# A change to a kernel

A Trainium2 kernel in raw Bass. Each change is traced through the code before it is run; then its result is given, and at the end why.

## The inputs

From the reference program:

~~~python
D_MODEL = 2048
BATCH = 1
SEQ = 256
DEPTH = 1
HEAD_DIM = 64
N_HEADS_SWA = 16
N_KV_SWA = 2
N_HEADS_FOX = 16
WINDOW = 128
BLOCK = 128
D_FF = 5632
CONV_WIDTH = 3
EPS = 1e-6
D_SWA = N_HEADS_SWA * HEAD_DIM
D_KV_SWA = N_KV_SWA * HEAD_DIM
D_FOX = N_HEADS_FOX * HEAD_DIM
D_MIX = D_SWA + D_FOX
D_IN = D_SWA + 2 * D_KV_SWA + 3 * D_FOX + N_HEADS_FOX
MIX_WIDTH = D_MODEL
HEAD_DIM_2 = 128
SB_HEADS = 8
SB_WIDTH = SB_HEADS * HEAD_DIM_2
SB_BLOCK = 128
GLA_HEADS = 4
GLA_HEAD_V = HEAD_DIM_2
GLA_HEAD_K = HEAD_DIM_2 // 2
GLA_WIDTH = GLA_HEADS * GLA_HEAD_V
GLA_KEY_WIDTH = GLA_HEADS * GLA_HEAD_K
GLA_GATE_RANK = 16
GLA_GATE_TAU = 16.0
GLA_CHUNK = 64
SGU_GROUPS = 4
SGU_WIDTH = MIX_WIDTH - SB_WIDTH - GLA_WIDTH
SGU_GROUP_DIM = SGU_WIDTH // SGU_GROUPS
SGU_CHUNK = 128
N_MIX_HEADS = MIX_WIDTH // HEAD_DIM_2
N_MEM = 256
XA_HEADS = 4
XA_HEAD_DIM = 128
XA_WIDTH = XA_HEADS * XA_HEAD_DIM
IN_WIDTH = sum(IN_SPLITS)
_drawn_inputs = setup_inputs
def setup_inputs(seed=0):
    out = dict(first_inputs(seed))
    for name, value in second_inputs(seed + 1).items():
        if name != "x":
            out[name + "_2"] = value
    return out
def setup_inputs(seed=0):
    import zlib
    import numpy as np
    out = dict(_drawn_inputs(seed))
    spreads = {}
    factors = {'conv_b': 3.208,
     'norm_mix_2': 5.144,
     'b_gla_gate_2': 7.893,
     'sgu_norm_2': 8.0,
     'b_sgu_2': 6.186,
     'out_norm_2': 8.0,
     'norm_xattn_2': 8.0,
     'norm_mem_2': 8.0,
     'final_norm_2': 2.76}
    for name, (base, spread) in spreads.items():
        noise = np.random.default_rng([zlib.crc32(name.encode()), seed]).standard_normal(out[name].shape)
        drawn = base * np.exp(spread * noise) if base else spread * noise
        out[name] = __import__('jax').numpy.asarray(drawn.astype(out[name].dtype))
    for name, factor in factors.items():
        out[name] = (out[name] * factor).astype(out[name].dtype)
    return out
~~~

## The kernel

This version passes the check below. Parts that the changes do not touch are left out, as marked.

~~~python
from contextlib import ExitStack
import concourse.bass as bass
from concourse import mybir
F32 = mybir.dt.float32
F32R = mybir.dt.float32r
BF16 = mybir.dt.bfloat16
I32 = mybir.dt.int32
ALU = mybir.AluOpType
ACT = mybir.ActivationFunctionType
AX = mybir.AxisListType.X
P = 128
S = 256
NB = S // P
# ... lines 14 to 17 left out
HD = 64
NH = 16
D_SWA = NH * HD
WINDOW = 128
D_FF = 5632
FFT = D_FF // P
# ... lines 24 to 31 left out
SGU_GROUPS = 4
XA_HEADS = 4
WIDE_SCALE = 128 ** -0.5
W = 512
PIECE = 1024
SLOTS = 4
KVF = 272
# ... lines 39 to 52 left out
PAIRS = NH
# ... lines 54 to 65 left out
BSGU_AT = KC * len(GAINS)
GAIN_ROWS = BSGU_AT + SGU_GROUPS
# ... lines 68 to 74 left out
def build(nc, A, out):
    with ExitStack() as ctx:
        def sem(name):
            return ctx.enter_context(nc.semaphore(name))
        def region(specs):
            with ExitStack() as scope:
                return [scope.enter_context(nc.sbuf_tensor(n, shape, dt)) for n, shape, dt in specs]
# ... lines 82 to 88 left out
        tri = keep("tri", [P, P])
        ones = keep("ones", [P, P])
        gains = keep("gains", [P, GAIN_ROWS])
        (conv,) = region([("conv", [P, 4, 2 * FFT], F32)])
        (gate_up,) = region([("gate_up", [33, S], F32)])
        keep("conv_place", [P, 4, 2 * FFT])
        keep("fr_spacer", [P, 8])
        fr_raw = keep("fr_raw", [P, KC, 16])
        fr_both = keep("fr_both", [P, KC, 32], F32R)
        fr_hi, fr_lo = fr_both[:, :, 0:16], fr_both[:, :, 16:32]
        stat = keep("stat", [P, 4 * 64])
        idle = ones[:, :].bitcast(BF16)
        part_sq = keep("part_sq", [P, NB, 8])
        x_row = keep("x_row", [P, S])
        keep("spacer", [P, 16])
        hT_hi, hT_lo = region([("hT_hi", [P, KC, S], F32R), ("hT_lo", [P, KC, S], F32R)])
# ... lines 105 to 120 stand in the diff
        g_hi, g_lo, cv_gate, cv_val, coef = region([
            ("g_hi", [P, FFT, S], F32R), ("g_lo", [P, FFT, S], F32R), ("cv_gate", [P, 4, S], F32),
            ("cv_val", [P, 4, S], F32), ("coef", [P, 2, 4, 4], F32)])
        with ExitStack() as scope:
            def loc(name, shape, dt=F32):
                return scope.enter_context(nc.sbuf_tensor(name, shape, dt))
            mix2 = loc("mix2", [P, NB, D])
            with ExitStack() as inner:
# ... lines 129 to 185 left out
        bank = [ctx.enter_context(nc.psum_tensor(f"bank{i}", [P, 512], F32)) for i in range(4)]
        upper = ctx.enter_context(nc.psum_tensor("upper", [P, 4, 512], F32))
        bank += [upper[:, i, :] for i in range(4)]
        raw_loaded = [sem(f"raw_loaded{i}") for i in range(SLOTS)]
        hi_ready, lo_ready, mm_done = sem("hi_ready"), sem("lo_ready"), sem("mm_done")
        banks_free = sem("banks_free")
        x_loaded = [sem(f"x_loaded{i}") for i in range(4)]
        x_first = sem("x_first")
        f_loaded = [sem(f"f_loaded{i}") for i in range(4)]
        rows_loaded, consts_loaded = sem("rows_loaded"), sem("consts_loaded")
        conv_loaded, conv_T, conv_ready = sem("conv_loaded"), sem("conv_T"), sem("conv_ready")
        fr_loaded, fr_split_hi, fr_split_lo, fr_done = sem("fr_loaded"), sem("fr_split_hi"), sem("fr_split_lo"), sem("fr_done")
        ident_ready, pool_ready, dve_ready = sem("ident_ready"), sem("pool_ready"), sem("dve_ready")
        rows_T, tables_ready, first_row = sem("rows_T"), sem("tables_ready"), sem("first_row")
        k_T, lf_ready, lf_cleared = [sem(n) for n in ("k_T", "lf_ready", "lf_cleared")]
        squares, mean_ready, root_ready, rstd_ready, scaled = (
# ... lines 202 to 207 stand in the diff
            sem(n) for n in ("scores_done", "biased_done", "row_max", "neg_max", "exp_done", "den_done", "recip_done",
                             "probs_T", "probsT_copied", "pv_done", "out_done")]
        gain_loaded, y_scaled, x_added = sem("gain_loaded"), sem("y_scaled"), sem("x_added")
        sq_first, mul_first, sums_ready = sem("sq_first"), sem("mul_first"), sem("sums_ready")
        up_scaled = sem("up_scaled")
        coef_ready, conv_tap2, conv_tap1, gelu_done, glu_done, g_hi_done, g_lo_done = [
            sem(n) for n in ("coef_ready", "conv_tap2", "conv_tap1", "gelu_done", "glu_done", "g_hi_done", "g_lo_done")]
        second_loaded, second_pool, second_dve = sem("second_loaded"), sem("second_pool"), sem("second_dve")
        r_one = sem("r_one")
        row_spread, row_ready = sem("row_spread"), sem("row_ready")
        swa_mean, swa_root, swa_rstd = sem("swa_mean"), sem("swa_root"), sem("swa_rstd")
        r_copied, gate_logits, ga_abs, ga_exp, ga_ln, ga_log, cum_done, b_ready = [
            sem(n) for n in ("r_copied", "gate_logits", "ga_abs", "ga_exp", "ga_ln", "ga_log", "cum_done", "b_ready")]
        cleared, rel_ready, decayed, qk_decayed, level_scores, level_added, gla_out, gla_copied = [
            sem(n) for n in ("cleared", "rel_ready", "decayed", "qk_decayed", "level_scores", "level_added", "gla_out", "gla_copied")]
        z_done, zs_done, zabs_done, zexp_done, zln_done, zmask_done, zmax_done, sp_done, spm_done, inc_done, t_done, a_done, so_done, so_copied = [
            sem(n) for n in ("z_done", "zs_done", "zabs_done", "zexp_done", "zln_done", "zmask_done", "zmax_done", "sp_done",
                             "spm_done", "inc_done", "t_done", "a_done", "so_done", "so_copied")]
        sgu_sq, sgu_mean, sgu_root, sgu_rstd, sgu_vn, sguT_done, sguT_ready, sgu_mixed, sgu_done = [
            sem(n) for n in ("sgu_sq", "sgu_mean", "sgu_root", "sgu_rstd", "sgu_vn", "sguT_done", "sguT_ready", "sgu_mixed", "sgu_done")]
        mem_loaded, hsq_done, hsum_done, hmean, hroot, hrstd, hscaled, hgated = [
            sem(n) for n in ("mem_loaded", "hsq_done", "hsum_done", "hmean", "hroot", "hrstd", "hscaled", "hgated")]
        xs_done, xmax_done, xneg_done, xexp_done, xrecip_done, xnorm_done, xpT_done, xpT_copied, xo_done, xo_hi, xo_lo = [
            sem(n) for n in ("xs_done", "xmax_done", "xneg_done", "xexp_done", "xrecip_done", "xnorm_done", "xpT_done",
                             "xpT_copied", "xo_done", "xo_hi", "xo_lo")]
        x_factors = sem("x_factors")
        stored, x_gained, first_block = sem("stored"), sem("x_gained"), sem("first_block")
        out_act, out_dve = sem("out_act"), sem("out_dve")
# ... lines 236 to 241 left out
        def turned_bank(p):
            return 4 if p == PAIRS - 1 else 6
# ... lines 244 to 270 left out
        def _(sp):
            def load(src, row, kcs, col, w, u, i=None, step=0):
# ... lines 273 to 275 left out
                rows = src[row:row + kcs * P]
# ... lines 277 to 285 left out
            def x_columns(lo, hi, done):
                sp.dma_start(x_tok[:, :, lo:hi], xr[:, :, lo:hi]).then_inc(done, 16)
# ... lines 288 to 297 left out
            def gain(name, lo, n, src):
                r = GAIN_AT[name] + lo
                sp.dma_start(gain_rows[r:r + n, :], src[0].rearrange("(k p) -> k p", p=P)).then_inc(rows_loaded, 16)
# ... lines 301 to 307 left out
            sp.dma_start(gain_rows[BSGU_AT:BSGU_AT + SGU_GROUPS, :], A["b_sgu_2"][0]).then_inc(rows_loaded, 16)
            for j in range(4):
                u = FIRST_PIECE[GROUP["kv_a"][0]] + j
                s = u % SLOTS
                rows = w_in[4 * j * P:4 * (j + 1) * P]
                sp.wait_ge(lo_ready, u - SLOTS + 1)
                dst = wide(raw, s, 4, KVF)
                sp.dma_start(dst[:, :, 0:256], rows[:, KA:KA + 256].rearrange("(k p) n -> p k n", p=P)).then_inc(raw_loaded[s], 16)
                sp.dma_start(dst[:, :, 256:KVF], rows[:, FB:FB + 16].rearrange("(k p) n -> p k n", p=P)).then_inc(f_loaded[j], 16)
# ... lines 317 to 354 left out
            for b in range(NB):
                for c, done in enumerate((out_act, out_dve)):
                    sp.wait_ge(done, b + 1)
                    cols = slice(c * D // 2, (c + 1) * D // 2)
                    sp.dma_start(orr[b][:, cols], mem_tok[:, b, cols]).then_inc(stored, 16)
            sp.wait_ge(stored, 16 * 2 * NB)
        @block.gpsimd
        def _(pool):
            pool.memset(ident[:, :], 0.0).then_inc(ident_ready, 1)
            pool.wait_ge(ident_ready, 1)
            pool.affine_select(out=ident[:, :], in_=ident[:, :], compare_op=ALU.not_equal, fill=1.0, base=0,
# ... lines 366 to 372 stand in the diff
            pool.dma_start(conv_rows[:, 0:3, :], A["conv_w"][0].rearrange("c (t p) -> t c p", p=P)).then_inc(conv_loaded, 16)
# ... lines 374 to 403 stand in the diff
            pool.dma_start(ffn_gain[:, :], A["post_ffn_g"][0].partition_broadcast(P)).then_inc(gain_loaded, 16)
            pool.wait_ge(mm_done, FIRST_PIECE[GROUP["gla_qk"][0]])
            pool.dma_start(gate_up[0:16, :], A["w_gla_gate_up_2"][0]).then_inc(second_loaded, 16)
            pool.dma_start(gate_up[16:32, :], A["w_gla_gate_up_2"][0]).then_inc(second_loaded, 16)
            pool.dma_start(gate_up[32:33, :], A["b_gla_gate_2"][0].rearrange("(a n) -> a n", a=1)).then_inc(second_loaded, 16)
            pool.dma_start(sgu_gain[:, :], A["sgu_norm_2"][0].partition_broadcast(P)).then_inc(second_loaded, 16)
            pool.dma_start(w_sgu[:, :, :], A["w_sgu_2"][0].rearrange("g t s -> t g s")).then_inc(second_loaded, 16)
            pool.memset(rT[:, :], 1.0).then_inc(r_one, 1)
            pool.iota(xor_s[:, :], [[0, P]], base=0, channel_multiplier=1).then_inc(second_pool, 1)
            pool.iota(xor_t[:, :], [[1, P]], base=0, channel_multiplier=0).then_inc(second_pool, 1)
# ... lines 414 to 418 left out
            pool.affine_select(out=sb_neg[:, :], in_=sb_neg[:, :], compare_op=ALU.is_gt, fill=-BIG, base=0,
                               pattern=[[1, P]], channel_multiplier=-1).then_inc(second_pool, 1)
            pool.affine_select(out=sb_one[:, :], in_=sb_one[:, :], compare_op=ALU.is_gt, fill=0.0, base=0,
                               pattern=[[1, P]], channel_multiplier=-1).then_inc(second_pool, 1)
            pool.affine_select(out=tri_neg[:, :], in_=tri_neg[:, :], compare_op=ALU.is_ge, fill=0.0, base=0,
                               pattern=[[-1, P]], channel_multiplier=1).then_inc(second_pool, 1)
            pool.wait_ge(so_copied, SB_HEADS)
            pool.dma_start(out_gain[:, :], A["final_norm_2"].partition_broadcast(P)).then_inc(gain_loaded, 16)
# ... lines 427 to 431 left out
        def _(act):
# ... lines 433 to 461 left out
            def warm(k, func):
                act.wait_ge(dve_ready, 1)
# ... lines 464 to 487 left out
            act.dma_start(gain_rows[0:KC, :], A["pre_mix_g"][0].rearrange("(k p) -> k p", p=P)).then_inc(first_row, 16)
# ... lines 489 to 524 left out
            def probs_copy(p):
                act.wait_ge(probs_T, p + 1)
                if p >= 2:
                    act.wait_ge(pv_done, p - 1)
                act.activation(probsT[:, p % 2, :, :], upper[:, turned_bank(p) - 4:turned_bank(p) - 2, 0:384], ACT.Copy).then_inc(probsT_copied, 1)
# ... lines 530 to 556 left out
            def keys_values():
# ... lines 558 to 563 left out
                act.activation(fz[:, 0, :], o[:, 256:KVF], ACT.Copy, scale=factor).then_inc(banks_free, 1)
# ... lines 565 to 568 left out
            def forget_logs(j):
                if j == 1:
                    act.wait_ge(f_z, 1)
                    act.activation(fa[:, :, :], fz[:, :, :], ACT.Abs).then_inc(f_abs, 1)
                    act.wait_ge(f_abs, 1)
                    act.activation(fa[:, :, :], fa[:, :, :], ACT.Exp, scale=-1.0).then_inc(f_exp, 1)
                if j == 2:
                    act.wait_ge(f_exp, 1)
                    act.activation(fa[:, :, :], fa[:, :, :], ACT.Ln, bias=1.0).then_inc(f_ln, 1)
# ... lines 578 to 893 left out
        def _(dve):
            def split(u, i=None, step=0, n=None):
# ... lines 896 to 901 left out
                dve.tensor_tensor(w_lo[:, s, at:at + n], raw[:, s, 0:n], w_hi[:, s, at:at + n].bitcast(F32),
                                  ALU.subtract).then_inc(lo_ready, 1)
# ... lines 904 to 923 left out
            def phase(n):
                at = GAIN_AT[PHASES[n]]
                for c in range(KC):
                    if c % 2 == 0:
                        dve.wait_ge(hiT_done, (KC * n + c) // 2 + 1)
                    dve.scalar_tensor_tensor(out=hT_lo[:, c, :], in0=bank[pair_bank(n, c // 2)][:, c % 2 * S:(c % 2 + 1) * S],
                                             scalar=gains[:, at + c:at + c + 1], in1=hT_hi[:, c, :].bitcast(F32),
                                             op0=ALU.mult, op1=ALU.subtract).then_inc(loT_done, 1)
            def rstd(n, k, n_sq, size, width=2):
# ... lines 933 to 935 left out
                dve.tensor_scalar(a, a, 1.0 / size, EPS, ALU.mult, ALU.add).then_inc(mean_ready, 1)
# ... lines 937 to 945 left out
            def total_squares(k, n=4):
                dve.tensor_reduce(st(k), part_sq[:, :, 0:n], AX, ALU.add).then_inc(sums_ready, 1)
                n_sums[0] += 1
                dve.wait_ge(sums_ready, n_sums[0])
            dve.memset(ones[:, :], 1.0).then_inc(dve_ready, 1)
            dve.memset(lf2[:, :, :], 0.0).then_inc(lf_cleared, 1)
            dve.wait_ge(rows_T, 1)
            dve.tensor_copy(gains[:, 0:KC], bank[6][:, 0:KC]).then_inc(tables_ready, 1)
            def first_chunks(q):
                at = GAIN_AT["pre_mix"]
                for c in range(4 * q, 4 * q + 4):
                    if c % 2 == 0:
                        dve.wait_ge(hiT_done, c // 2 + 1)
                    dve.scalar_tensor_tensor(out=hT_lo[:, c, :], in0=x_bank(c, "q_a"), scalar=gains[:, at + c:at + c + 1],
                                             in1=hT_hi[:, c, :].bitcast(F32), op0=ALU.mult, op1=ALU.subtract).then_inc(loT_done, 1)
            def rows_out(dst, g, b):
                dve.tensor_tensor(dst, out_of(g, b).rearrange("p (a n) -> p a n", n=S),
                                  x_row[:, :].unsqueeze(1).broadcast_to([P, 2, S]), ALU.mult).then_inc(banks_free, 1)
# ... lines 964 to 979 left out
            dve.tensor_scalar(st(0), st(0), 1.0 / D, EPS, ALU.mult, ALU.add).then_inc(mean_ready, 1)
            split(9)
            dve.wait_ge(root_ready, 1)
            dve.reciprocal(st(0), st(0)).then_inc(rstd_ready, 1)
            split(10)
            def bias(p):
                s, r = p % 2, p % 3
# ... lines 987 to 992 stand in the diff
                        slope = 2.0 ** (-8.0 * (h + 1) / NH)
                        ins = dve.scalar_tensor_tensor(out=biased[:, s, t, :], in0=distm[:, :], scalar=-slope * HD ** 0.5,
                                                       in1=bank[4 + t][:, 0:384], op0=ALU.mult, op1=ALU.add)
# ... lines 996 to 1002 stand in the diff
                for b, (lo, hi) in enumerate(((0, 128), (128, 384))):
                    dve.tensor_reduce(by_head(mx)[:, :, b], biased[:, s, :, lo:hi], AX, ALU.max).then_inc(row_max, 1)
                dve.wait_ge(row_max, 2 * (p + 1))
                if p < NH // 2:
                    dve.scalar_tensor_tensor(out=by_head(nm), in0=by_head(mx), scalar=-HD ** -0.5,
                                             in1=broadcast(sink_neg[:, 2 * p:2 * p + 2], [P, 2, NB]), op0=ALU.mult, op1=ALU.min
                                             ).then_inc(neg_max, 1)
                else:
                    dve.tensor_scalar(nm, mx, -HD ** -0.5, None, ALU.mult).then_inc(neg_max, 1)
            def recip(p):
# ... lines 1013 to 1017 left out
                if p < NH // 2:
                    dve.tensor_tensor(rd, den, es, ALU.add).then_inc(den_done, 1)
# ... lines 1020 to 1023 left out
            def normalise(p):
                dve.wait_ge(pv_done, p + 1)
                dve.wait_ge(recip_done, p + 1)
                dve.tensor_tensor(work[:, :, 2 * p * HD:2 * (p + 1) * HD].rearrange("p b (t n) -> p b t n", n=HD),
                                  bank[values_bank(p)][:, 0:S].rearrange("p (t b n) -> p b t n", b=NB, n=HD),
                                  by_head(st_pair(49 + p % 3)).rearrange("p t b -> p b t").unsqueeze(3).broadcast_to([P, NB, 2, HD]),
                                  ALU.mult).then_inc(out_done, 1)
            def pair(p):
                if p >= 2:
                    normalise(p - 2)
                bias(p)
# ... lines 1035 to 1044 stand in the diff
                    dve.tensor_copy(x_row[:, :], bank[7][:, 0:S]).then_inc(row_ready, 1)
                    dve.wait_ge(row_ready, 1)
                    for b in range(NB):
                        rows_out(qaT[:, 2 * b:2 * b + 2, :], 0, b)
            def keys_values():
                dve.wait_ge(rstd_ready, 1)
                o, factor = out_of(1, 1), st(0)[:, 1:2]
                for d in range(2):
                    dve.tensor_scalar(k_dup[:, 1, :, d, :], o[:, 0:P].rearrange("p (v n) -> p v n", v=2), factor, None, ALU.mult)
                dve.tensor_scalar(va[:, 1, :], o[:, P:2 * P], factor, None, ALU.mult)
                dve.tensor_scalar(fz[:, 1, :], o[:, 256:KVF], factor, None, ALU.mult).then_inc(banks_free, 1)
                dve.wait_ge(banks_free, evacuated(1))
                dve.tensor_tensor(fz[:, :, :], fz[:, :, :], bf[:, :].unsqueeze(1).broadcast_to([P, NB, 16]), ALU.add).then_inc(f_z, 1)
            def second_queries(j):
                if j == 1:
                    dve.wait_ge(f_z, 1)
                    dve.tensor_scalar(fm[:, :, :], fz[:, :, :], 0.0, None, ALU.min).then_inc(f_min, 1)
                    dve.wait_ge(k_T, 1)
                    dve.tensor_copy(ka2[:, :, :], bank[5][:, :].rearrange("p (v n) -> p v n", v=2)).then_inc(k_copied, 1)
                if j == 3:
# ... lines 1065 to 1072 stand in the diff
                    dve.tensor_copy(gains[:, KC:GAIN_ROWS], bank[4][:, 4 * 2 * FFT + KC:4 * 2 * FFT + GAIN_ROWS]).then_inc(tables_ready, 1)
# ... lines 1074 to 1084 stand in the diff
                rows_out(qaT[:, 4 + 2 * b:6 + 2 * b, :], 2, b)
            def k_rows(g, tile):
                for b in range(NB):
                    rows_out(kbT[:, tile + 2 * b:tile + 2 * b + 2, :], g, b)
            def q_rows(g, tile):
                for b in range(NB):
                    rows_out(qbT[:, tile + 2 * b:tile + 2 * b + 2, :], g, b)
            def out_phase(chunks):
                at = GAIN_AT["grp"]
                for c in chunks:
                    if c % 2 == 0:
                        dve.wait_ge(hiT_done, (KC + c) // 2 + 1)
                    dve.scalar_tensor_tensor(out=out_t(c)[1], in0=bank[pair_bank(1, c // 2)][:, c % 2 * S:(c % 2 + 1) * S],
                                             scalar=gains[:, at + c:at + c + 1], in1=out_t(c)[0].bitcast(F32),
                                             op0=ALU.mult, op1=ALU.subtract).then_inc(loT_done, 1)
            def last_sides(j, n):
                if j in (2, 6):
                    pair(2 * n + j // 4)
                if n == 5 and j == 0:
                    dve.wait_ge(squares, 6)
                    dve.tensor_scalar(half_stat(0), half_stat(0), 1.0 / D_SWA, EPS, ALU.mult, ALU.add).then_inc(swa_mean, 1)
                    dve.wait_ge(swa_root, 1)
                    dve.reciprocal(half_stat(0), half_stat(0)).then_inc(swa_rstd, 1)
            def projected(g):
                name = PLAN[g][0]
                e = GROUP[name].index(g)
                if name == "v_b":
                    token_out(vb[:, 1, W * e:W * (e + 1)], g, 0)
# ... lines 1113 to 1116 left out
            for n, g in enumerate(range(3, 8)):
# ... lines 1118 to 1137 left out
            dve.wait_ge(out_done, PAIRS)
            dve.wait_ge(squares, 12)
            dve.tensor_reduce(half_stat(1), part_sq[:, :, 0:3], AX, ALU.add).then_inc(sums_ready, 1)
            n_sums[0] += 1
            dve.wait_ge(sums_ready, n_sums[0])
            dve.tensor_scalar(half_stat(1), half_stat(1), 1.0 / D_SWA, EPS, ALU.mult, ALU.add).then_inc(mean_ready, 1)
# ... lines 1144 to 1146 left out
            for b in range(NB):
                dve.tensor_scalar(work[:, b, 2 * W:3 * W], work[:, b, 2 * W:3 * W], head_factor(b, 2), None, ALU.mult).then_inc(scaled, 1)
# ... lines 1149 to 1161 left out
            def residual(n, k, src, m, done):
# ... lines 1163 to 1165 left out
                for b in range(NB):
                    for c in range(2):
                        cols = slice(c * D // 2, (c + 1) * D // 2)
                        dve.scalar_tensor_tensor(out=x_tok[:, b, cols], in0=src[:, b, cols], scalar=st(k)[:, b:b + 1],
                                                 in1=x_tok[:, b, cols], op0=ALU.mult, op1=ALU.add).then_inc(x_added, 1)
# ... lines 1171 to 1175 left out
            def onto_x_rows(c, blocks):
                cols = slice(c * D // 2, (c + 1) * D // 2)
                for b in blocks:
                    dve.scalar_tensor_tensor(out=x_tok[:, b, cols], in0=work[:, b, cols], scalar=st(2)[:, b:b + 1],
                                             in1=x_tok[:, b, cols], op0=ALU.mult, op1=ALU.add).then_inc(x_added, 1)
            def f_chunks(chunks):
                at = GAIN_AT["pre_ffn"]
                for c in chunks:
                    if c % 2 == 0:
                        dve.wait_ge(hiT_done, (2 * KC + c) // 2 + 1)
                    dve.scalar_tensor_tensor(out=hT_lo[:, c, :], in0=f_bank(c), scalar=gains[:, at + c:at + c + 1],
                                             in1=hT_hi[:, c, :].bitcast(F32), op0=ALU.mult, op1=ALU.subtract).then_inc(loT_done, 1)
            def f_side(j):
                if j in (0, 1):
                    f_chunks(range(8 + 4 * j, 12 + 4 * j))
                if j == 2:
                    dve.wait_ge(squares, 16)
                    total_squares(3, 2)
                    dve.tensor_scalar(st(3), st(3), 1.0 / D, EPS, ALU.mult, ALU.add).then_inc(mean_ready, 1)
# ... lines 1195 to 1207 left out
            def taps(e, i):
                g = GROUP["w_up"][e]
                cv = (cv_gate, cv_val)[e]
                for b in range(NB):
                    o = bank[2 * (g % 2) + b][:, :].rearrange("p (a n) -> p a n", n=S)
                    dve.tensor_tensor(o, o, x_row[:, :].unsqueeze(1).broadcast_to([P, 2, S]), ALU.mult).then_inc(up_scaled, 1)
# ... lines 1214 to 1230 left out
            def glu_lo(i):
                dve.wait_ge(g_hi_done, i + 1)
                dve.tensor_tensor(g_lo[:, bass.ds(i * 4, 4), :], cv_val[:, :, :], g_hi[:, bass.ds(i * 4, 4), :].bitcast(F32),
                                  ALU.subtract).then_inc(g_lo_done, 1)
# ... lines 1235 to 1269 left out
            def onto_rows(c, blocks):
                cols = slice(c * D // 2, (c + 1) * D // 2)
                for b in blocks:
                    dve.scalar_tensor_tensor(out=x_tok[:, b, cols], in0=y_tok[b][:, cols], scalar=st(4)[:, b:b + 1],
                                             in1=x_tok[:, b, cols], op0=ALU.mult, op1=ALU.add).then_inc(x_added, 1)
            def x_chunks(chunks):
                at = GAIN_AT["norm_mix_2"]
                for c in chunks:
                    if c % 2 == 0:
                        dve.wait_ge(hiT_done, (3 * KC + c) // 2 + 1)
                    dve.scalar_tensor_tensor(out=hT_lo[:, c, :], in0=x_bank(c), scalar=gains[:, at + c:at + c + 1],
                                             in1=hT_hi[:, c, :].bitcast(F32), op0=ALU.mult, op1=ALU.subtract).then_inc(loT_done, 1)
            def x_side(j):
                if j in (0, 1):
                    x_chunks(range(8 + 4 * j, 12 + 4 * j))
                if j == 2:
                    dve.wait_ge(squares, 20)
                    total_squares(5, 2)
                    dve.tensor_scalar(st(5), st(5), 1.0 / D, EPS, ALU.mult, ALU.add).then_inc(mean_ready, 1)
                if j == 3:
# ... lines 1290 to 1292 left out
                    dve.tensor_tensor(fr_lo[:, :, :], fr_raw[:, :, :], fr_hi[:, :, :].bitcast(F32), ALU.subtract).then_inc(fr_split_lo, 1)
# ... lines 1294 to 1305 left out
            def level_masks():
# ... lines 1307 to 1310 left out
                dve.tensor_scalar(prod[:, 0:P], tri[:, :], -1024.0, 1024.0, ALU.mult, ALU.add).then_inc(second_dve, 1)
                dve.wait_ge(second_dve, 3)
                dve.tensor_tensor(lev[:, :], lev[:, :], prod[:, 0:P], ALU.add).then_inc(second_dve, 1)
# ... lines 1314 to 1336 left out
            def gate_logs():
                dve.wait_ge(ga_ln, 1)
                dve.scalar_tensor_tensor(out=la[:, :, :].rearrange("p a b -> p (a b)"), in0=bank[5][:, :], scalar=0.0,
                                         in1=la[:, :, :].rearrange("p a b -> p (a b)"), op0=ALU.min, op1=ALU.subtract).then_inc(ga_log, 1)
# ... lines 1341 to 1343 left out
            def level(n):
# ... lines 1345 to 1356 left out
                dve.tensor_tensor(halves(decay[:, 1, :], 0), ref, bv[:, :, 0:half], ALU.subtract).then_inc(rel_ready, 1)
# ... lines 1358 to 1398 left out
            def stick(i):
# ... lines 1400 to 1416 left out
                if 2 <= i < SB_HEADS + 2:
# ... lines 1418 to 1420 left out
                    dve.tensor_tensor(z_m[:, k % 2, :], z_m[:, k % 2, :], bank[5 + k % 2][:, 0:384], ALU.add).then_inc(t_done, 1)
# ... lines 1422 to 1427 left out
            def sgu_norm():
                a = st(14)
                dve.wait_ge(sgu_sq, 2)
                dve.tensor_scalar(a, a, 1.0 / 512, EPS, ALU.mult, ALU.add).then_inc(sgu_mean, 1)
# ... lines 1432 to 1438 left out
            def sgu_weights():
                dve.wait_ge(sguT_done, 1)
                dve.tensor_tensor(w_sguT[:, :, :], bank[6][:, :].rearrange("p (g t) -> p g t", t=P),
                                  tri[:, :].unsqueeze(1).broadcast_to([P, SGU_GROUPS, P]), ALU.mult).then_inc(sguT_ready, 1)
            def sgu_result():
                dve.wait_ge(sgu_mixed, 2)
                for b in range(NB):
                    for k in range(SGU_GROUPS):
                        dve.scalar_tensor_tensor(out=mix2[:, b, 1536 + k * P:1536 + (k + 1) * P], in0=bank[4 + b][:, k * P:(k + 1) * P],
                                                 scalar=gains[:, BSGU_AT + k:BSGU_AT + k + 1], in1=sgu_u[:, b, k * P:(k + 1) * P],
                                                 op0=ALU.add, op1=ALU.mult).then_inc(sgu_done, 1)
# ... lines 1450 to 1462 left out
            def mem_mean():
                a = st(6)
                dve.wait_ge(squares, 22)
                dve.tensor_scalar(a, a, 1.0 / D, EPS, ALU.mult, ALU.add).then_inc(mean_ready, 1)
# ... lines 1467 to 1472 left out
            def head_squares(b):
# ... lines 1474 to 1481 left out
                dve.tensor_reduce(stat[:, 128 + 16 * b:144 + 16 * b], sq.rearrange("p (h n) -> p h n", n=P), AX, ALU.add).then_inc(hsum_done, 1)
# ... lines 1483 to 1487 left out
            dve.tensor_scalar(hs, hs, 1.0 / P, EPS, ALU.mult, ALU.add).then_inc(hmean, 1)
            def gated(j):
# ... lines 1490 to 1493 left out
                if j in (2, 4):
                    b = j // 2 - 1
                    m = mix2[:, b, :].rearrange("p (h n) -> p h n", n=P)
                    dve.tensor_tensor(m, m, stat[:, 128 + 16 * b:144 + 16 * b].unsqueeze(2).broadcast_to([P, 16, P]), ALU.mult).then_inc(hscaled, 1)
# ... lines 1498 to 1508 left out
            def onto_x(g, i, step, col):
                for b in range(NB):
                    dst = x_tok[:, b, bass.ds(col, W)] if i is not None else x_tok[:, b, col:col + W]
                    dve.tensor_tensor(dst, out_of(g, b), dst, ALU.add).then_inc(banks_free, 1)
            def x_chunks(e):
                at = GAIN_AT["norm_xattn_2"]
                for c in range(4 * e, 4 * e + 4):
                    if c % 2 == 0:
                        dve.wait_ge(hiT_done, (6 * KC + c) // 2 + 1)
                    dve.scalar_tensor_tensor(out=xT_lo[:, c, :], in0=bank[4 + c // 2 % 4][:, c % 2 * S:(c % 2 + 1) * S],
                                             scalar=gains[:, at + c:at + c + 1], in1=xT_hi[:, c, :].bitcast(F32),
                                             op0=ALU.mult, op1=ALU.subtract).then_inc(loT_done, 1)
# ... lines 1521 to 1524 left out
            def x_side(j):
                if j == 1:
# ... lines 1527 to 1529 left out
                    dve.tensor_scalar(st(7), st(7), 1.0 / D, EPS, ALU.mult, ALU.add).then_inc(mean_ready, 1)
# ... lines 1531 to 1550 left out
            def x_out_lo(h):
                dve.wait_ge(xo_hi, h + 1)
                dve.tensor_tensor(hT_lo[:, h, :], bank[4 + h][:, 0:S], hT_hi[:, h, :].bitcast(F32), ALU.subtract).then_inc(xo_lo, 1)
# ... lines 1554 to 1581 left out
            def last_sum(b):
                g = GROUP["xo"][3]
                dst = x_tok[:, b, 3 * W:D]
                dve.tensor_tensor(dst, out_of(g, b), dst, ALU.add).then_inc(banks_free, 1)
            def last_factor(b):
                a = st(16)[:, b:b + 1]
                dve.wait_ge(sq_first, 22 + b + 1)
                dve.tensor_reduce(a, part_sq[:, b, 0:4], AX, ALU.add).then_inc(sums_ready, 1)
                n_sums[0] += 1
                dve.wait_ge(sums_ready, n_sums[0])
                dve.tensor_scalar(a, a, 1.0 / D, EPS, ALU.mult, ALU.add).then_inc(mean_ready, 1)
# ... lines 1593 to 1609 left out
        def _(pe):
# ... lines 1611 to 1614 left out
            def group(g, mode, i=None, step=0, kcs=(2,) * 8, a_hi=hT_hi, a_lo=hT_lo, first=None, ahead=4, chunks=False, side=None,
# ... lines 1616 to 1624 left out
                for j, n in enumerate(kcs):
# ... lines 1626 to 1628 left out
                    hi, lo = wide(w_hi, s, n, W, at), wide(w_lo, s, n, W, at)
                    for c in range(n):
                        if first is not None:
                            pe.wait_ge(loT_done, first * KC + max(k + 1, ahead))
# ... lines 1633 to 1666 left out
            pe.wait_ge(dve_ready, 1)
# ... lines 1668 to 1670 left out
            pe.transpose(bank[6][:, 0:KC], gain_rows[0:KC, :], ident[0:KC, 0:KC]).then_inc(rows_T, 1)
# ... lines 1672 to 1685 left out
            def keys_values():
                for j in range(4):
                    u = FIRST_PIECE[1] + j
                    pe.wait_ge(lo_ready, u + 1)
                    hi, lo = wide(w_hi, u % SLOTS, 4, KVF, place(u)), wide(w_lo, u % SLOTS, 4, KVF, place(u))
                    for c in range(4):
                        k = 4 * j + c
                        for b in range(NB):
                            ins = three(bank[2 + b][:, 0:KVF], hT_hi[:, k, b * P:(b + 1) * P], hT_lo[:, k, b * P:(b + 1) * P],
                                        hi[:, c, :], lo[:, c, :], k == 0, k == KC - 1)
# ... lines 1696 to 1699 left out
            def spread_factors(k):
                for b in range(NB):
                    ins = pe.matmul(bank[7][:, b * P:(b + 1) * P], st(k)[:, b:b + 1].broadcast_to([P, P]), ident[:, :],
# ... lines 1703 to 1709 left out
                                           k_dup[:, b, v, :, :].rearrange("p d n -> p (d n)"), ident[:, :])
                ins.then_inc(k_T, 1)
            def table_rows():
                pe.wait_ge(conv_loaded, 32)
                pe.wait_ge(rows_loaded, 16 * 8)
                pe.wait_ge(first_row, 16)
                for c in range(4):
                    pe.transpose(bank[4][:, c * 2 * FFT:(c + 1) * 2 * FFT], conv_rows[:, c, :], ident[0:2 * FFT, 0:2 * FFT])
# ... lines 1718 to 1731 stand in the diff
                if p == 0:
                    pe.wait_ge(k_copied, 1)
                    pe.wait_ge(banks_free, evacuated(2))
# ... lines 1735 to 1741 stand in the diff
                swa = p < NH // 2
                c = p % (NH // 2)
                blocks = ((0, 128), (128, 384))
                for b, (lo, hi) in enumerate(blocks):
                    for t in range(2):
# ... lines 1747 to 1766 stand in the diff
                    for c in range(3):
                        ins = pe.transpose(bank[turned_bank(p) + t][:, c * P:(c + 1) * P], probs[:, p % 2, t, c * P:(c + 1) * P], ident[:, :])
                ins.then_inc(probs_T, 1)
            def values(p):
                pe.wait_ge(probsT_copied, p + 1)
                if p < 10:
                    pe.wait_ge(banks_free, evacuated(3 + p // 2))
                elif p < 14:
# ... lines 1775 to 1779 left out
                for t in range(2):
                    h = (2 * p + t) % NH
                    def v(b, h=h):
                        return va[:, b, h // 8 * HD:(h // 8 + 1) * HD] if p < NH // 2 else vb[:, b, h * HD:(h + 1) * HD]
                    o, turned = bank[values_bank(p)][:, t * P:(t + 1) * P], probsT[:, p % 2, t, :]
                    pe.matmul(o[:, 0:HD], turned[:, 0:128], v(0), start=True, stop=True)
                    pe.matmul(o[:, HD:P], turned[:, 128:256], v(0), start=True, stop=False)
                    ins = pe.matmul(o[:, HD:P], turned[:, 256:384], v(1), start=False, stop=True)
                ins.then_inc(pv_done, 1)
# ... lines 1789 to 1798 left out
                    if side:
                        side(j)
                    if j == piece:
                        nudge()
                return both
            def second_queries(j):
                if j == 1:
                    key_rows()
# ... lines 1807 to 1814 stand in the diff
            group(0, "T", first=0, ahead=2, side=lambda j: first_chunks(j // 2 + 1) if j in (0, 2, 4) else None)
            keys_values()
            group(2, "T", side=second_queries)
            def out_phase(quads):
                for q in quads:
                    if q == 0:
                        pe.wait_ge(banks_free, evacuated(READER[1] - 2))
# ... lines 1822 to 1828 left out
                    for c in (2 * q, 2 * q + 1):
                        for b in range(NB):
                            ins = pe.transpose(bank[pair_bank(1, q)][:, c % 2 * S + b * P:c % 2 * S + (b + 1) * P],
                                               work[:, b, c * P:(c + 1) * P], ident[:, :])
                    ins.then_inc(tr_done, 1)
            def out_piece(g, j, k0):
                u, pair = FIRST_PIECE[g] + j, 2 * (g % 2)
                pe.wait_ge(lo_ready, u + 1)
                hi, lo = wide(w_hi, u % SLOTS, 2, W), wide(w_lo, u % SLOTS, 2, W)
                for c in range(2):
# ... lines 1839 to 1841 left out
                    for b in range(NB):
                        ins = three(bank[pair + b][:, :], a_hi[:, b * P:(b + 1) * P], a_lo[:, b * P:(b + 1) * P],
                                    hi[:, c, :], lo[:, c, :], k == 0, k == KC - 1)
# ... lines 1845 to 1850 left out
            for n, g in enumerate(range(3, 9)):
# ... lines 1852 to 1999 left out
            def stick(i):
# ... lines 2001 to 2008 left out
                if 2 <= i < SB_HEADS + 2:
# ... lines 2010 to 2015 left out
                    pe.matmul(bank[5 + r][:, P:256], ones_neg[:, :], z_p[:, r, 256:384], start=False, stop=True,
                              skip_group_check=True).then_inc(inc_done, 1)
# ... lines 2018 to 2093 left out
            def xo_chunk(k):
# ... lines 2095 to 2097 left out
                hi, lo = [wide(w, u % SLOTS, 2, W, place(u))[:, k % 2, :] for w in (w_hi, w_lo)]
# ... lines 2099 to 2121 left out
            for b in range(NB):
                for k in range(XA_HEADS):
                    hi, lo = [wide(w, (u + k // 2) % SLOTS, 2, W, place(u + k // 2))[:, k % 2, :] for w in (w_hi, w_lo)]
# ... lines 2125 to 2145 left out
~~~

## The check

Each version is built for the chip and then run in the instruction-level simulator with its race detector on. The run must end, and the outputs must be finite and agree with the reference within bounds. A version can fail by a data race, a semaphore race, a deadlock, NaN or inf, wrong values, a read of memory that it has not written, or a refusal by the build. The simulator fills memory that was never written with NaN and refuses most reads of bytes that still belong to an earlier tile.

## Change 1, to the kernel above

~~~diff
--- before.py
+++ after.py
@@ -105,16 +105,18 @@
         (y_all,) = region([("y_all", [P, 4, D], F32)])
         ffn_gain, y_tok = y_all[:, 0, :], (y_all[:, 3, :], y_all[:, 1, :])
         hold = ctx.enter_context(nc.sbuf_tensor("h_place", [P, 2 * KC * S], F32))
-        (work, _, qaT, _, ka2, va, qbT, kbT, vb, eye2, eye_f, distm, foxm, probs, probsT, biased, sink, sink_neg,
-         bf, fz, fm, fa, lf2, c8, cT2, gain_rows, conv_rows, junk, junk_d) = region([
+        (work, _, qaT, _, ka2, va, qbT, kbT, vb, distm, foxm, probs, probsT, biased, sink, sink_neg,
+         bf, fz, fm, fa, lf2, c8, cT, gain_rows, conv_rows, junk, past_row) = region([
              ("work", [P, NB, D], F32), ("sT_place", [P, D], F32), ("qaT", [P, 8, S], F32), ("ka_spacer", [P, 3 * S], F32),
              ("ka2", [P, 2, S], F32), ("va", [P, NB, P], F32), ("qbT", [P, 8, S], F32), ("kbT", [P, 8, S], F32),
-             ("vb", [P, NB, 1024], F32), ("eye2", [P, NH], F32R), ("eye_f", [P, NH], F32), ("distm", [P, 384], F32), ("foxm", [P, 384], F32),
+             ("vb", [P, NB, 1024], F32), ("distm", [P, 384], F32), ("foxm", [P, 384], F32),
              ("probs", [P, 2, 2, 384], F32), ("probsT", [P, 2, 2, 384], F32), ("biased", [P, 2, 2, 384], F32),
              ("sink", [P, NH], F32), ("sink_neg", [P, NH], F32), ("bf", [P, 16], F32), ("fz", [P, NB, 16], F32),
              ("fm", [P, NB, 16], F32), ("fa", [P, NB, 16], F32), ("lf2", [P, NB, P], F32), ("c8", [P, NB, 16], F32),
-             ("cT2", [P, S], F32R), ("gain_rows", [GAIN_ROWS, P], F32), ("conv_rows", [2 * FFT, 4, P], F32),
-             ("junk", [P, 2048], BF16), ("junk_d", [P, 2048], BF16)])
+             ("cT", [NH, S], F32), ("gain_rows", [GAIN_ROWS, P], F32), ("conv_rows", [2 * FFT, 4, P], F32),
+             ("junk", [P, 2048], BF16), ("past_row", [P, 2, S], F32)])
+        cum = nc.dram_tensor("cum", (NH, S), F32, kind="Internal").ap()
+        _, past = region([("past_after", [P, 8192], F32), ("past", [P, 2, 2, 384], F32)])
         k_dup = work[:, :, 0:256].rearrange("p b (v d n) -> p b v d n", v=2, d=2)
         _, sT_hi, sT_lo = region([("sT_after", [P, NB, D], F32), ("sT_hi", [P, 8, S], F32R), ("sT_lo", [P, 8, S], F32R)])
         _, mix_gain = region([("mix_gain_after", [P, 11776], F32), ("mix_gain", [P, D], F32)])
@@ -202,6 +204,7 @@
             sem("squares"), sem("mean_ready"), sem("root_ready"), sem("rstd_ready"), sem("scaled"))
         scaled_act = sem("scaled_act")
         tr_done, hiT_done, loT_done = sem("tr_done"), sem("hiT_done"), sem("loT_done")
+        cum_stored, row_loaded, past_ready = sem("cum_stored"), sem("row_loaded"), sem("past_ready")
         k_copied = sem("k_copied")
         f_z, f_abs, f_exp, f_ln, f_min, f_log, f_cum, f_c = [sem("f_" + n) for n in ("z", "abs", "exp", "ln", "min", "log", "cum", "c")]
         scores_done, biased_done, row_max, neg_max, exp_done, den_done, recip_done, probs_T, probsT_copied, pv_done, out_done = [
@@ -366,7 +369,6 @@
                                pattern=[[-1, P]], channel_multiplier=1).then_inc(ident_ready, 1)
             pool.memset(tri[:, :], 1.0).then_inc(pool_ready, 1)
             pool.memset(foxm[:, :], 0.0).then_inc(pool_ready, 1)
-            pool.memset(eye_f[:, :], 0.0).then_inc(pool_ready, 1)
             pool.iota(distm[:, 0:128], [[-1, 128]], base=0, channel_multiplier=1, allow_small_or_imprecise_dtypes=True).then_inc(pool_ready, 1)
             pool.iota(distm[:, 128:384], [[-1, 256]], base=128, channel_multiplier=1, allow_small_or_imprecise_dtypes=True).then_inc(pool_ready, 1)
             pool.wait_ge(x_loaded[3], 16)
@@ -374,30 +376,48 @@
             pool.dma_start(conv_rows[:, 3, :], A["conv_b"][0].rearrange("(t p) -> t p", p=P)).then_inc(conv_loaded, 16)
             pool.dma_start(sink[:, :], A["sinks"][0].partition_broadcast(P)).then_inc(consts_loaded, 16)
             pool.dma_start(bf[:, :], A["b_forget"][0].partition_broadcast(P)).then_inc(consts_loaded, 16)
-            pool.wait_ge(pool_ready, 5)
+            pool.wait_ge(pool_ready, 4)
             pool.affine_select(out=tri[:, :], in_=tri[:, :], compare_op=ALU.is_ge, fill=0.0, base=0,
                                pattern=[[1, P]], channel_multiplier=-1).then_inc(pool_ready, 1)
-            pool.affine_select(out=eye_f[:, :], in_=eye_f[:, :], compare_op=ALU.not_equal, fill=1.0, base=0,
-                               pattern=[[-1, NH]], channel_multiplier=1).then_inc(pool_ready, 1)
             for t, fill in ((distm, BIG), (foxm, -BIG)):
                 pool.affine_select(out=t[:, 0:128], in_=t[:, 0:128], compare_op=ALU.is_ge, fill=fill, base=0,
                                    pattern=[[-1, 128]], channel_multiplier=1).then_inc(pool_ready, 1)
                 pool.affine_select(out=t[:, 128:384], in_=t[:, 128:384], compare_op=ALU.is_ge, fill=fill, base=128,
                                    pattern=[[-1, 256]], channel_multiplier=1).then_inc(pool_ready, 1)
-            pool.wait_ge(pool_ready, 11)
-            pool.affine_select(out=eye_f[:, :], in_=eye_f[:, :], compare_op=ALU.not_equal, fill=1.0, base=-32,
-                               pattern=[[-1, NH]], channel_multiplier=1).then_inc(pool_ready, 1)
+            pool.wait_ge(pool_ready, 9)
             pool.affine_select(out=distm[:, 128:384], in_=distm[:, 128:384], compare_op=ALU.is_ge, fill=BIG,
                                base=WINDOW - 1 - 128, pattern=[[1, 256]], channel_multiplier=-1).then_inc(pool_ready, 1)
-            for n, first in ((13, 64), (14, 96)):
-                pool.wait_ge(pool_ready, n)
-                pool.affine_select(out=eye_f[:, :], in_=eye_f[:, :], compare_op=ALU.not_equal, fill=1.0, base=-first,
-                                   pattern=[[-1, NH]], channel_multiplier=1).then_inc(pool_ready, 1)
+            def past_rows(p):
+                n = p - NH // 2
+                if n:
+                    pool.wait_ge(past_ready, 2 * n)
+                pool.dma_start(past_row[:, :, :], cum[2 * n:2 * n + 2, :].partition_broadcast(P)).then_inc(row_loaded, 16)
+            def past_gates(p):
+                n = p - NH // 2
+                if n == 1:
+                    pool.wait_ge(pv_done, NH // 2)
+                if n >= 2:
+                    pool.wait_ge(biased_done, p - 1)
+                pool.wait_ge(row_loaded, 16 * (n + 1))
+                for lo, hi in ((0, 128), (128, 384)):
+                    pool.tensor_tensor(past[:, p % 2, :, lo:hi], past_row[:, :, 0:hi - lo],
+                                       foxm[:, lo:hi].unsqueeze(1).broadcast_to([P, 2, hi - lo]), ALU.add).then_inc(past_ready, 1)
+            pool.wait_ge(f_c, 2)
+            pool.dma_start(cum[:, :], cT[:, :]).then_inc(cum_stored, 16)
+            pool.wait_ge(cum_stored, 16)
+            for p in range(NH // 2, NH // 2 + 4):
+                past_rows(p)
+                past_gates(p)
+            past_rows(NH // 2 + 4)
             pool.wait_ge(swa_rstd, 1)
             for c in range(2):
                 for b in range(NB):
                     part = work[:, b, c * W:(c + 1) * W]
                     pool.tensor_tensor(part, part, head_factor(b, c).broadcast_to([P, W]), ALU.mult).then_inc(scaled, 1)
+            for p in range(NH // 2 + 4, PAIRS):
+                past_gates(p)
+                if p + 1 < PAIRS:
+                    past_rows(p + 1)
             pool.wait_ge(scores_done, PAIRS)
             pool.dma_start(mix_gain[:, :], A["post_mix_g"][0].partition_broadcast(P)).then_inc(gain_loaded, 16)
             pool.wait_ge(mm_done, FIRST_PIECE[GROUP["w_down"][0]])
@@ -987,6 +1007,8 @@
                 dve.wait_ge(scores_done, p + 1)
                 if p >= 2:
                     dve.wait_ge(exp_done, p - 1)
+                if p >= NH // 2:
+                    dve.wait_ge(past_ready, 2 * (p - NH // 2 + 1))
                 for t in range(2):
                     h = (2 * p + t) % NH
                     if p < NH // 2:
@@ -996,7 +1018,7 @@
                     else:
                         for b, (lo, hi) in enumerate(((0, 128), (128, 384))):
                             ins = dve.scalar_tensor_tensor(out=biased[:, s, t, lo:hi], in0=bank[4 + t][:, lo:hi],
-                                                           scalar=c8[:, b, h:h + 1], in1=foxm[:, lo:hi], op0=ALU.add, op1=ALU.add)
+                                                           scalar=c8[:, b, h:h + 1], in1=past[:, s, t, lo:hi], op0=ALU.add, op1=ALU.add)
                 ins.then_inc(biased_done, 1)
                 dve.wait_ge(biased_done, p + 1)
                 mx, nm = st_pair(52 + r), st_pair(40 + r)
@@ -1035,10 +1057,9 @@
                 if p >= 1:
                     recip(p - 1)
             dve.wait_ge(mm_done, FIRST_PIECE[1])
-            dve.wait_ge(pool_ready, 15)
+            dve.wait_ge(pool_ready, 10)
             dve.wait_ge(consts_loaded, 32)
             dve.tensor_scalar(sink_neg[:, :], sink[:, :], -1.0, None, ALU.mult).then_inc(dve_ready, 1)
-            dve.tensor_copy(eye2[:, :], eye_f[:, :]).then_inc(dve_ready, 1)
             def first_rows(j):
                 if j == 1:
                     dve.wait_ge(row_spread, 1)
@@ -1065,8 +1086,7 @@
                     dve.wait_ge(f_ln, 1)
                     dve.wait_ge(f_min, 1)
                     dve.wait_ge(lf_cleared, 1)
-                    for d in range(4):
-                        dve.tensor_tensor(lf2[:, :, 32 * d:32 * d + 16], fm[:, :, :], fa[:, :, :], ALU.subtract).then_inc(lf_ready, 1)
+                    dve.tensor_tensor(lf2[:, :, 0:NH], fm[:, :, :], fa[:, :, :], ALU.subtract).then_inc(lf_ready, 1)
                 if j == 4:
                     dve.wait_ge(conv_T, 1)
                     dve.tensor_copy(conv[:, :, :].rearrange("p a b -> p (a b)"), bank[4][:, 0:4 * 2 * FFT]).then_inc(conv_ready, 1)
@@ -1074,11 +1094,7 @@
                 if j == 6:
                     dve.wait_ge(f_cum, 1)
                     dve.tensor_scalar(c8[:, :, :].rearrange("p a b -> p (a b)"), bank[6][:, 0:32], HD ** 0.5, None, ALU.mult).then_inc(f_c, 1)
-                    dve.tensor_scalar(cT2[:, :], bank[7][:, 0:S], -HD ** 0.5, None, ALU.mult).then_inc(f_c, 1)
-                    dve.wait_ge(f_c, 2)
-                    for rows in (slice(32, 48), slice(96, 112)):
-                        dve.scalar_tensor_tensor(out=cT2[rows, :], in0=bank[7][rows, 0:S], scalar=-HD ** 0.5,
-                                                 in1=cT2[rows, :].bitcast(F32), op0=ALU.mult, op1=ALU.subtract).then_inc(f_c, 1)
+                    dve.tensor_scalar(cT[:, :], bank[7][0:NH, 0:S], -HD ** 0.5, None, ALU.mult).then_inc(f_c, 1)
             group(1, side=first_rows, take=keys_values)
             group(2, side=second_queries)
             for b in range(NB):
@@ -1718,14 +1734,14 @@
                 pe.transpose(bank[4][:, 4 * 2 * FFT:4 * 2 * FFT + GAIN_ROWS], gain_rows[:, :], ident[0:GAIN_ROWS, 0:GAIN_ROWS]
                              ).then_inc(conv_T, 1)
             def forget_sums():
-                pe.wait_ge(lf_ready, 4)
+                pe.wait_ge(lf_ready, 1)
                 pe.wait_ge(row_ready, 1)
                 pe.matmul(bank[6][:, 0:16], tri[:, :], lf2[:, 0, 0:16], start=True, stop=True)
                 pe.matmul(bank[6][:, 16:32], ones[:, :], lf2[:, 0, 0:16], start=True, stop=False)
                 pe.matmul(bank[6][:, 16:32], tri[:, :], lf2[:, 1, 0:16], start=False, stop=True)
-                pe.matmul(bank[7][:, 0:128], lf2[:, 0, :], tri[:, :], start=True, stop=True)
-                pe.matmul(bank[7][:, 128:256], lf2[:, 0, :], ones[:, :], start=True, stop=False)
-                pe.matmul(bank[7][:, 128:256], lf2[:, 1, :], tri[:, :], start=False, stop=True).then_inc(f_cum, 1)
+                pe.matmul(bank[7][0:NH, 0:128], lf2[:, 0, 0:NH], tri[:, :], start=True, stop=True)
+                pe.matmul(bank[7][0:NH, 128:256], lf2[:, 0, 0:NH], ones[:, :], start=True, stop=False)
+                pe.matmul(bank[7][0:NH, 128:256], lf2[:, 1, 0:NH], tri[:, :], start=False, stop=True).then_inc(f_cum, 1)
             def scores(p):
                 if p >= 1:
                     pe.wait_ge(biased_done, p)
@@ -1735,7 +1751,6 @@
                     pe.wait_ge(conv_ready, 1)
                     pe.wait_ge(tables_ready, 2)
                 if p == NH // 2:
-                    pe.wait_ge(f_c, 4)
                     pe.wait_ge(banks_free, evacuated(5))
                 if p == 12:
                     pe.wait_ge(banks_free, evacuated(7))
@@ -1747,20 +1762,14 @@
                         rows = slice(t * HD, (t + 1) * HD)
                         q = (qaT if swa else qbT)[rows, c, b * P:(b + 1) * P]
                         k = ka2[rows, p // 4, 0:hi - lo] if swa else kbT[rows, c, 0:hi - lo]
-                        ins = pe.matmul(bank[4 + t][:, lo:hi], q, k, start=b == 0, stop=swa, skip_group_check=True)
-                if not swa:
-                    for b, (lo, hi) in enumerate(blocks):
-                        for t in range(2):
-                            rows, h = slice(t * HD, (t + 1) * HD), 2 * c + t
-                            ins = pe.matmul(bank[4 + t][:, lo:hi], eye2[rows, h:h + 1].broadcast_to([HD, P]), cT2[rows, 0:hi - lo],
-                                            start=False, stop=True, skip_group_check=True)
+                        ins = pe.matmul(bank[4 + t][:, lo:hi], q, k, start=b == 0, stop=True, skip_group_check=True)
                 ins.then_inc(scores_done, 1)
             def turn(p):
                 pe.wait_ge(exp_done, p + 1)
                 if 1 <= p < PAIRS - 1:
                     pe.wait_ge(probsT_copied, p)
                 if p == 0:
-                    pe.wait_ge(f_c, 4)
+                    pe.wait_ge(f_c, 2)
                 if p == PAIRS - 1:
                     pe.wait_ge(biased_done, PAIRS)
                 for t in range(2):
@@ -1807,8 +1816,8 @@
                 if j == 3:
                     table_rows()
                 if j == 5:
-                    pe.wait_ge(dve_ready, 3)
-                    pe.wait_ge(pool_ready, 15)
+                    pe.wait_ge(dve_ready, 2)
+                    pe.wait_ge(pool_ready, 10)
                     forget_sums()
             first_chunks(0)
             stay_warm(7, 6)
~~~

### Trace

1. Hunks in order.
   - Region list: `eye2`, `eye_f`, `junk_d` go; `cT2` becomes `cT` [16,256] F32; `past_row` [P,2,S] is new, as are DRAM `cum` and the overlay `past`.
   - Semaphores: `cum_stored`, `row_loaded`, `past_ready`.
   - Pool start: the `eye_f` work goes; `pool_ready` waits become 4 and 9.
   - Pool middle: a store of `cT`, row loads, and `past_gates` before and after the `swa_rstd` scaling.
   - DVE `bias`: a wait on `past_ready`; `in1` becomes `past`.
   - DVE setup: `pool_ready` 10, no `eye2` copy.
   - DVE `second_queries`: one `lf2` write; `cT` from `bank[7][0:NH]`; no corrections.
   - PE: `lf_ready` 1, 16-row sums in bank 7, no rank-one matmuls in `scores`, `f_c` 2 in `turn`, `dve_ready` 2, `pool_ready` 10.

2. Where does `past` lie? Both regions start right after `hold`. `past_after` is 8192*4 = 32768 bytes. In the first region `work` is 2*2048*4 = 16384, `sT_place` 8192 and `qaT` 8*256*4 = 8192, which sum to 32768. So `past` begins at `ka_spacer`. Its size is 2*2*384*4 = 6144 bytes: slot 0 (3072) is exactly `ka_spacer` (3*256*4), and slot 1 (3072) is `ka2` (2048) plus `va` (1024). `qbT` is untouched. `sT_lo` runs from 24576 to 32768 and stops short of it. `mix_gain` begins at 47104, past the end at 38912.

3. Is slot 1 overwritten while `ka2` or `va` is live? Slot 1 is first written at p=9, n=1, after `pool.wait_ge(pv_done, NH // 2)`. Count 8 comes from `values(7)`, the last with `p < NH // 2`, hence the last reader of `va`. `ka2` is read by `scores(0..7)`. Matmuls complete in program order, so those are finished provided `scores(7)` precedes `values(7)`; the chain scores, bias, exp, turn, probs copy, values forces that. The writers of `ka2` and `va` were awaited by PE earlier. The overlay is ordered.

4. Slot 0 at p=8 waits only for `f_c` and the row. `ka_spacer` has no name bound to it, so no printed line reads or writes those bytes as anything else at that time.

5. Slot reuse. p=10 (slot 0) waits `biased_done >= 9`, so bias 0..8 are complete, including the slot 0 reader. p=11 waits 10, covering bias 9. p=15 waits 14, covering bias 13. Each is exactly its slot's previous reader.

6. `past_row` is one buffer. `past_rows` for n waits `past_ready >= 2n`, and each `past_gates` increments twice, so the earlier gates have finished reading: n=1 waits 2, n=4 waits 8, n=7 waits 14. `past_gates` waits `row_loaded >= 16*(n+1)`. Only one load is in flight, since each load follows completed gates, which followed the prior load; no partial counts mix. `cum` is read after `cum_stored >= 16`, the completion wait that the Trainium skill's DMA page requires, as queue order alone does not order this read after the store's write.

7. Does Pool deadlock with DVE? `past_gates(9)` needs `pv_done` 8. DVE `pair(9)` first runs `normalise(7)`, which itself waits `pv_done >= 8`, and only then `bias(9)` waits `past_ready >= 4`. So count 8 never depended on bias 9. Gates 10 and 11 need bias counts 9 and 10, both finished by the end of pair 9. `last_sides` runs pairs 8 and 9 at n=4, then at n=5, j=0 gives `swa_rstd`, then pair 10 at j=2.

8. So Pool reaches `swa_rstd` having produced `past_ready` 8, enough for pairs 10 (6) and 11 (8). `past_rows(12)` is already issued. After scaling, gates 12 need `biased_done` 11, from bias 10, which needs only `past_ready` 6. Gates 15 need 14. Each wait points backwards. `scaled` is still issued before any later gate, so a consumer of the scaling does not wait for pair 12.

9. Could Pool's early block on `f_c` starve its producers? `f_c` needs `forget_sums`, which needs `pool_ready` 10, the tables, and `conv_loaded`, `rows_loaded` and `consts_loaded`. Pool's `conv_rows`, `sink` and `bf` transfers and its tenth increment all precede `pool.wait_ge(f_c, 2)`. No cycle.

10. Counts. Pool: `tri`, `foxm` and two iotas make 4; the `tri` select makes 5; four selects make 9; the last `distm` select makes 10. `foxm` is complete at 9, and Pool itself waited 9 before reading it in `past_gates`. `dve_ready`: `ones` 1, `sink_neg` 2. `lf_ready`: one write over two blocks, 1. All agree with the new waits.

11. Removed waits. DVE formerly waited `f_c` itself before its later `c8` reads. Does `bias(8)` now read `c8` unordered? Its new wait on `past_ready >= 2` follows Pool's wait on `f_c >= 2`, so `c8` is complete. The DVE page's warning about same-engine read-after-write is met by this chain. `scores(8)` dropped `f_c` 4, but no longer reads `cT2`. `turn(0)` waits 2, meaning both the `c8` and `cT` readers of banks 6 and 7 are done before it writes them.

12. PSUM in `scores`. `start=b == 0` clears the bank's bits and writes columns 0:128; b=1 without start finds columns 128:384 clear and overwrites. That suits banks 4 and 5 alike, each holding one t. In bank 7, the second `start=True` clears the bits of a finished group, whose data remains; the third matmul adds only in 128:256. DVE reads only partitions 0:16, the written ones.

13. Values. Old: qk + c8[query] + foxm + (-8c[key]). New: `past` = row + `foxm`, with row `cum[2n+t]` and h = (2p+t)%16 = 2n+t. Block 0 uses keys 0:128, block 1 keys 0:256, matching `kbT[rows, c, 0:hi - lo]`. The factor `-HD ** 0.5` is kept.

14. Operands. Pool's `tensor_tensor` is SBUF only, F32, at most 3 dims, shapes [P,2,128] and [P,2,256]. `bias` has one PSUM tensor and one SBUF tensor. The broadcast load repeats only its source. The region shrinks. Whether left-out lines still name `junk_d` cannot be read here.

15. Weighing: no printed line gives a fault. The riskiest new access is Pool's write of `past` slot 1 over `ka2` and `va`, closed by `pool.wait_ge(pv_done, NH // 2)`; next is Pool's interleaving around `swa_rstd`, which traces without a cycle. What remains is acceptance of the Internal DRAM tensor and unseen uses of the moved bytes. The expectation is that the version passes.

Verdict before the run: it passes the check (chance of passing: 86 in 100).

### Result

The version passed the check.

## Why change 1 passed

A near version failed with a data race:

~~~text
RaceCondition: Single-core race (core 0)
WRITE(sT_lo) without proper synchronization with prior op WRITE(qaT) which is Pool instruction #40, but this WRITE is only synchronized with Pool instructions through #37.
Prior Instruction I-1269 :  PL TensorTensor wait:S[row_loaded]>=80 out=[dt.float32@qaT_set:[[2048, 128], [384, 2], [1, 128]]] in=[dt.float32@qaT_set+1536:[[2048, 128], [256, 2], [1, 128]], dt.float32@foxm_set:[[384, 128], [0, 2], [1, 128]]] op=AluOpType.add  update:S[past_ready]++1
[cut]
~~~

From that version to this one:

~~~diff
--- before.py
+++ after.py
@@ -107,5 +107,5 @@
         hold = ctx.enter_context(nc.sbuf_tensor("h_place", [P, 2 * KC * S], F32))
         (work, _, qaT, _, ka2, va, qbT, kbT, vb, distm, foxm, probs, probsT, biased, sink, sink_neg,
-         bf, fz, fm, fa, lf2, c8, cT, gain_rows, conv_rows, junk, junk_d) = region([
+         bf, fz, fm, fa, lf2, c8, cT, gain_rows, conv_rows, junk, past_row) = region([
              ("work", [P, NB, D], F32), ("sT_place", [P, D], F32), ("qaT", [P, 8, S], F32), ("ka_spacer", [P, 3 * S], F32),
              ("ka2", [P, 2, S], F32), ("va", [P, NB, P], F32), ("qbT", [P, 8, S], F32), ("kbT", [P, 8, S], F32),
@@ -115,8 +115,7 @@
              ("fm", [P, NB, 16], F32), ("fa", [P, NB, 16], F32), ("lf2", [P, NB, P], F32), ("c8", [P, NB, 16], F32),
              ("cT", [NH, S], F32), ("gain_rows", [GAIN_ROWS, P], F32), ("conv_rows", [2 * FFT, 4, P], F32),
-             ("junk", [P, 2048], BF16), ("junk_d", [P, 2048], BF16)])
+             ("junk", [P, 2048], BF16), ("past_row", [P, 2, S], F32)])
         cum = nc.dram_tensor("cum", (NH, S), F32, kind="Internal").ap()
-        past = qaT[:, 0:6, :].rearrange("p a b -> p (a b)").rearrange("p (s t n) -> p s t n", s=2, t=2)
-        past_row = qaT[:, 6:8, :]
+        _, past = region([("past_after", [P, 8192], F32), ("past", [P, 2, 2, 384], F32)])
         k_dup = work[:, :, 0:256].rearrange("p b (v d n) -> p b v d n", v=2, d=2)
         _, sT_hi, sT_lo = region([("sT_after", [P, NB, D], F32), ("sT_hi", [P, 8, S], F32R), ("sT_lo", [P, 8, S], F32R)])
@@ -396,4 +395,6 @@
             def past_gates(p):
                 n = p - NH // 2
+                if n == 1:
+                    pool.wait_ge(pv_done, NH // 2)
                 if n >= 2:
                     pool.wait_ge(biased_done, p - 1)
@@ -405,5 +406,4 @@
             pool.dma_start(cum[:, :], cT[:, :]).then_inc(cum_stored, 16)
             pool.wait_ge(cum_stored, 16)
-            pool.wait_ge(scores_done, NH // 2)
             for p in range(NH // 2, NH // 2 + 4):
                 past_rows(p)
~~~

The easiest place to break was the storage of the new row-plus-mask tile, because the overlays starting after `hold` share bytes. `work` (16384), `sT_place` (8192) and `qaT` (8192) end at 32768. `sT_after` (16384) and `sT_hi` (8192) put `sT_lo` at 24576 to 32768, exactly the bytes of `qaT`.

The near version kept `past` and `past_row` inside `qaT`. Its message names the Pool `TensorTensor` I-1269, waiting `S[row_loaded]>=80`. That is n = 4, pair 12, writing the first 128 columns of slot 0. A later `sT_lo` write was ordered with Pool only through #37, not #40. The message does not print that writer; it is likely the DVE `out_phase`, which has no wait on `past_ready`.

Here `("past_after", [P, 8192], F32)` pushes `past` to 32768 through 38912, beyond `sT_lo`, and `past_row` becomes a tensor of its own at the end of the first region, clear of `qaT`. Slot 0 then lies on the unnamed `ka_spacer`. Slot 1 lies on `ka2` and `va`, and `pool.wait_ge(pv_done, NH // 2)` holds Pool until their last readers finish.

The rule, that two accesses to the same bytes, at least one of them a write, need an ordering, comes from the check and the message. The layout comes from the code.

On a chip. No chip run of this version is shown, and a pass in the simulator leaves that open.

The trace in hindsight. Step 2 decided it: it computed that `sT_lo` "stops short" of `past`, which is the overlap the near version had. Step 3 closed the cost of the move, the overlay on `ka2` and `va`.

Step 7's placement of the `last_sides` calls at n = 5 rests on left-out lines. Step 14 left open whether unseen lines still name `junk_d`; the passing run settles that for this build, along with acceptance of the Internal DRAM tensor. The trace compared `past` with `sT_lo` and `mix_gain`, but not with the later overlay `g_hi`, which covers 0 to 45056. The pass shows no race there in the simulator.

To carry over. When a change gives new data a home in reused SBUF, add up the byte offsets of every overlay on that stretch, and check that each later writer waits for the new data's last access, as well as that the old tenant is finished.
